# A change to a kernel

A Trainium2 kernel in raw Bass. Each change is traced through the code before it is run; then its result is given, and at the end why.

## The inputs

From the reference program:

~~~python
D_MODEL = 1024
BATCH = 1
SEQ = 1024
DEPTH = 1
SSM_GROUP = 16
SSM_GROUPS = 32
SSM_WIDTH = SSM_GROUP * SSM_GROUPS
SSM_STATE = 64
HEAD_DIM = 64
HEADS_PER_GROUP = 8
ATTN_PATTERNS = ((128, 1), (512, 4), (2048, 16))
N_ATTN_GROUPS = 3
ATTN_WIDTH = HEADS_PER_GROUP * HEAD_DIM
QKV_WIDTH = N_ATTN_GROUPS * ATTN_WIDTH
QBLK = 128
IN_WIDTH = SSM_WIDTH + 3 * QKV_WIDTH + 2 * D_MODEL
SPLIT_POINTS = (SSM_WIDTH, SSM_WIDTH + QKV_WIDTH, SSM_WIDTH + 2 * QKV_WIDTH,
                SSM_WIDTH + 3 * QKV_WIDTH, SSM_WIDTH + 3 * QKV_WIDTH + D_MODEL)
N_EXPERTS = 64
TOP_K = 8
N_EXPERT_GROUPS = 8
TOPK_GROUPS = 4
EXPERT_HIDDEN = 256
SHARED_HIDDEN = 256
ROUTED_SCALE = 2.5
DISPATCH_BLK = 128
LN_EPS = 1e-5
DEEPNORM_ALPHA = (2 * DEPTH) ** 0.25
DEEPNORM_BETA = (8 * DEPTH) ** -0.25
kernel_name = "s5_dilated_attn_gated_moe_deepnorm"
~~~

The reference program's inputs, by name, type and shape:

~~~text
x: float32 [1, 1024, 1024]
w_in: float32 [1, 1024, 7168]
b_in: float32 [1, 7168]
ssm_lam_re: float32 [1, 32, 64]
ssm_lam_im: float32 [1, 32, 64]
ssm_log_dt: float32 [1, 32]
ssm_b_re: float32 [1, 32, 64, 16]
ssm_b_im: float32 [1, 32, 64, 16]
ssm_c_re: float32 [1, 32, 16, 64]
ssm_c_im: float32 [1, 32, 16, 64]
ssm_d: float32 [1, 32, 16]
w_glu: float32 [1, 512, 512]
w_br_ssm: float32 [1, 512, 1024]
w_br_attn: float32 [1, 512, 1024]
w_out: float32 [1, 1024, 1024]
ln1_g: float32 [1, 1024]
ln1_b: float32 [1, 1024]
router_w: float32 [1, 1024, 64]
router_bias: float32 [1, 64]
exp_w_gate: float32 [1, 64, 1024, 256]
exp_w_up: float32 [1, 64, 1024, 256]
exp_w_down: float32 [1, 64, 256, 1024]
sh_w_gate: float32 [1, 1024, 256]
sh_w_up: float32 [1, 1024, 256]
sh_w_down: float32 [1, 256, 1024]
ln2_g: float32 [1, 1024]
ln2_b: float32 [1, 1024]
~~~

## The kernel

This version passes the check below. Parts that the changes do not touch are left out, as marked.

~~~python
from contextlib import ExitStack
import numpy as np
import concourse.bass as bass
from concourse import mybir
F32 = mybir.dt.float32
F32R = mybir.dt.float32r
BF16 = mybir.dt.bfloat16
FP16 = mybir.dt.float16
I32 = mybir.dt.int32
ALU = mybir.AluOpType
ACT = mybir.ActivationFunctionType
AX = mybir.AxisListType
P = 128
# ... lines 14 to 16 left out
NT = L // P
SSM_W, SSM_C, SSM_G, SSM_N = 512, 16, 32, 64
PAIRS = SSM_G // 2
T = 8
NCH = L // T
KP0 = (T - 1) * SSM_C
NG, NH, DH = 3, 8, 64
HP = NH // 2
# ... lines 25 to 38 left out
class Chain:
    def __init__(self, eng, sem):
        self.eng, self.sem, self.base, self.n = eng, sem, 0, 0
# ... lines 42 to 49 left out
    def loop(self, i, per_turn):
        self.before, self.n, self.per_turn = self.base + self.n, 0, per_turn
        self.base = self.before + i * per_turn
# ... lines 53 to 55 left out
def mm3(eng, out, lh, ll, rh, rl, first, last):
    eng.matmul(out, lh, rh, start=first, stop=False, skip_group_check=True)
# ... lines 58 to 67 left out
    def sb(self, name, shape, dt=F32):
        return self.stack.enter_context(self.nc.sbuf_tensor(name, shape, dt))
    def ps(self, name, shape, dt=F32):
        return self.stack.enter_context(self.nc.psum_tensor(name, shape, dt))
    def sem(self, name):
        self.sems.append(self.nc.alloc_semaphore(name))
        return self.sems[-1]
# ... lines 75 to 83 left out
        ch = Chain(pool, chain_sem)
# ... lines 85 to 90 left out
        ch(pool.iota(odd, pattern=[[-1, P]], base=0, channel_multiplier=1, allow_small_or_imprecise_dtypes=True))
# ... lines 92 to 97 left out
        ch(pool.affine_select(out=band, in_=band, compare_op=ALU.is_ge, fill=-NEG, base=0,
                              pattern=[[1, 2 * P]], channel_multiplier=-1))
        ch(pool.affine_select(out=pair, in_=pair, compare_op=ALU.is_ge, fill=-NEG, base=0,
                              pattern=[[-1, P]], channel_multiplier=1))
        ch.sync()
        ch(pool.affine_select(out=band, in_=band, compare_op=ALU.is_ge, fill=-NEG, base=P,
                              pattern=[[-1, 2 * P]], channel_multiplier=1))
# ... lines 105 to 107 left out
def s5_parameters(pool, sem, t, out):
    ch = Chain(pool, sem)
# ... lines 110 to 141 left out
    for part in (6.28125, 1.9350051879882812e-3, 3.0199159819e-7):
# ... lines 143 to 178 left out
    while half < T:
        now, new = slice(1, half + 1), slice(half + 1, 2 * half + 1)
# ... lines 181 to 189 left out
    for j in range(T):
        ch(pool.tensor_copy(out["rpow_re"][:, :, j], pr[:, :, T - 1 - j]))
        ch(pool.tensor_copy(out["rpow_im"][:, :, j], pi[:, :, T - 1 - j]))
    for j, (src, sign) in enumerate(((pr, 1.0), (pr, 1.0), (pi, 1.0), (pi, -1.0))):
        ch(pool.tensor_scalar(out["scan_fac"][:, j // 2, (j % 2) * PAIRS:(j % 2 + 1) * PAIRS],
                              src[:, :, T], sign, 0.0, ALU.mult, ALU.add))
    ch.sync()
class FirstWeights:
    RAW, WR, TURNS = 3, 2, NG * HP
# ... lines 199 to 203 left out
        self.qk_raw, self.both = by_k(self.raw[:, 0:1024]), self.raw[:, 1024:2048].rearrange("p (a b) -> p a b", a=4)
# ... lines 205 to 218 left out
            sp.dma_start(self.v_raw[:, n, :], self.w_d[:, n, C_V:C_V + 512]).then_inc(self.ld_v[n], 16)
    def split_hi(self, act):
        act.wait_ge(self.ld_qk, 16)
        act.activation(self.q_hi, self.qk_raw, ACT.Copy, scale=-LO).then_inc(self.hi_made, 1)
    def split_lo(self, dve):
        dve.wait_ge(self.hi_made, 1)
        dve.scalar_tensor_tensor(out=self.q_lo, in0=self.qk_raw, scalar=-LO, in1=self.q_hi.bitcast(F32),
                                 op0=ALU.mult, op1=ALU.subtract).then_inc(self.lo_made, 1)
def mixer_input(nc, m, cst, io, xT_hi, xT_lo, keep, scr, first):
    with ExitStack() as stack:
        a = Memory(nc, stack)
        x_tok = keep["x_tok"]
        RAW, WR = 4, 2
        k_resp = a.sb("k_resp", [SSM_C, SSM_G, P])
        w_raw = first.raw[:, :].rearrange("p (j n) -> p j n", j=RAW)
        w_hi, w_lo = (t[:, :].rearrange("p (j n) -> p j n", j=WR) for t in (first.hi, first.lo))
        bias_u = a.sb("bias_u", [P, SSM_W])
        bias_rows = a.sb("bias_rows", [NB_COL, P])
        u_tok = keep["u_tok"]
        lam_rows = a.sb("lam_rows", [PAIRS, 3, P])
        dt_rows = a.sb("dt_rows", [PAIRS, 2])
        lam_raw = a.sb("lam_raw", [P, 3, PAIRS])
        b_raw = a.sb("b_raw", [P, 2, PAIRS, SSM_C])
        b_bar = a.sb("b_bar", [P, 2, PAIRS, SSM_C])
        c_rows = a.sb("c_rows", [P, 2, 2, P])
        c_col = a.sb("c_col", [P, 2, PAIRS, SSM_C])
        c_pow = a.sb("c_pow", [P, 2, PAIRS, T + 1, SSM_C])
        prod = [keep["ut_all"][:, :], keep["states"][:, :, :, :].rearrange("p r a k -> p (r a k)")]
        scratch = a.sb("lam_scratch", [P, 24, PAIRS])
        scratch_w = a.sb("pow_scratch", [P, 4, PAIRS * T // 2])
        bits = a.sb("lam_bits", [P, PAIRS], I32)
        rden = a.sb("rden", [P, PAIRS])
        par = {n: a.sb("s5_" + n, [P, PAIRS, w]) for n, w in
               (("pow_re", T + 1), ("pow_im", T + 1), ("rpow_re", T), ("rpow_im", T))}
        par |= {n: a.sb("s5_" + n, [P, PAIRS]) for n in ("fac_re", "fac_im")}
        par["scan_fac"] = keep["scan_fac"]
# ... lines 255 to 261 stand in the diff
        d_row = a.sb("d_row", [SSM_C, SSM_G, SSM_C])
        ps_x = a.ps("ps_x", [P, 4, 512])
        ps_u = a.ps("ps_u", [P, NT // 2, 2, 256])
        ld_x = [a.sem(f"ld_x{j}") for j in range(NT)]
        ld_dt, dt_ready, ld_lam, lam_copied = (a.sem(n) for n in ("ld_dt", "dt_ready", "ld_lam", "lam_copied"))
        ld_w = [a.sem(f"ld_uw{j}") for j in range(RAW)]
        ld_par, ld_bias = a.sem("ld_par"), a.sem("ld_bias")
        x_turned, x_hi_made, x_lo_made = a.sem("x_turned"), a.sem("x_hi_made"), a.sem("x_lo_made")
        p_turned, p_copied = a.sem("p_turned"), a.sem("p_copied")
        w_hi_made, w_lo_made, w_used = a.sem("uw_hi_made"), a.sem("uw_lo_made"), a.sem("uw_used")
        u_done, u_evac = a.sem("u_done"), a.sem("u_evac")
# ... lines 273 to 278 stand in the diff
        ident = cst["ident"]
        x_d = io["x"][0].rearrange("(p s) d -> p s d", s=NT)
        w_d = io["w_in"][0].rearrange("(q k) n -> q k n", k=KD)
        b_row = io["b_in"]
# ... lines 283 to 289 stand in the diff
        LATER = {0: (8,), 1: (9,), 2: (10,), 3: (11,), 4: (12,), 5: (13, 14), 6: (15,)}
        def split_hi(act, n):
            act.wait_ge(ld_w[n % RAW], 16 * (n // RAW + 1))
            half, k = divmod(n - WR, KD)
            if k == KD - 1 and half >= 0:
                act.wait_ge(u_done, 4 * (half + 1))
            elif half >= 0:
                act.wait_ge(w_used, (KD - 1) * half + k + 1)
            act.activation(w_hi[:, n % WR, :], w_raw[:, n % RAW, :], ACT.Copy).then_inc(w_hi_made, 1)
        def s5_inputs(dve, ch):
            dve.wait_ge(fac_ready, 1)
            dve.wait_ge(ld_par, 16 * (2 + 8 + 1))
            fr, fi = (par[n][:, :].unsqueeze(2).broadcast_to((P, PAIRS, SSM_C)) for n in ("fac_re", "fac_im"))
            pb = [prod[j][:, 0:PAIRS * SSM_C].rearrange("p (a c) -> p a c", c=SSM_C) for j in range(2)]
            for part, op in enumerate((ALU.subtract, ALU.add)):
                ch(dve.tensor_tensor(pb[0], b_raw[:, part, :, :], fr, ALU.mult))
                ch.do(dve.tensor_tensor(pb[1], b_raw[:, 1 - part, :, :], fi, ALU.mult))
                ch.do(dve.tensor_tensor(b_bar[:, part, :, :], pb[0], pb[1], op))
        def s5_outputs(dve, ch, step):
            W4 = (P, PAIRS, T + 1, SSM_C)
            pp = [prod[j][:, 0:PAIRS * (T + 1) * SSM_C].rearrange("p (a t c) -> p a t c", t=T + 1, c=SSM_C) for j in range(2)]
            cc = [c_col[:, j, :, :].unsqueeze(2).broadcast_to(W4) for j in range(2)]
            power = [par[n][:, :, :].unsqueeze(3).broadcast_to(W4) for n in ("pow_re", "pow_im")]
            part, step = divmod(step, 3)
            if step < 2:
                if (part, step) == (0, 0):
                    dve.wait_ge(p_copied, N_PAR)
                    dve.wait_ge(pow_ready, 1)
                ch.do(dve.tensor_tensor(pp[step], cc[step], power[(step + part) % 2], ALU.mult))
            elif part == 0:
                ch.do(dve.tensor_tensor(c_pow[:, 0], pp[0], pp[1], ALU.subtract))
            else:
                ch.do(dve.scalar_tensor_tensor(out=c_pow[:, 1], in0=pp[0], scalar=-1.0, in1=pp[1],
                                               op0=ALU.mult, op1=ALU.subtract))
                dve.sem_inc(cpow_ready, 1)
        with nc.Block() as block:
            @block.sync
            def _(sp):
# ... lines 328 to 330 left out
                    sp.dma_start(w_raw[:, n % RAW, :], w_d[:, n % KD, 0:SSM_W]).then_inc(ld_w[n % RAW], 16)
                for s in range(NT):
                    sp.dma_start(x_tok[:, s, :], x_d[:, s, :]).then_inc(ld_x[s], 16)
                    if 2 <= s < 2 + RAW:
                        load_w(s - 2)
                for n in range(RAW, 2 * RAW - 1):
                    load_w(n)
                for j, n in enumerate(("ssm_b_re", "ssm_b_im")):
                    sp.dma_start(b_raw[:, j, :, :], io[n][0].rearrange("(a g) n c -> (g n) a c", g=2)).then_inc(ld_par, 16)
                for j, n in enumerate(("ssm_c_re", "ssm_c_im")):
                    for half in range(2):
                        for g in range(2):
                            sp.dma_start(c_rows[:, j, half, SSM_N * g:SSM_N * g + SSM_N],
                                         io[n][0, 16 * half + g:16 * half + 16:2].rearrange("a c n -> a c n")).then_inc(ld_par, 16)
                sp.dma_start(d_row[:, :, :], io["ssm_d"].rearrange("o g c -> o (g c)").broadcast_to((SSM_C, SSM_G * SSM_C))
                             .rearrange("p (g c) -> p g c", c=SSM_C)).then_inc(ld_par, 16)
                sp.dma_start(bias_u[:, :], b_row[:, 0:SSM_W].broadcast_to((P, SSM_W))).then_inc(ld_bias, 16)
                for n in range(2 * RAW - 1, 2 * KD):
                    load_w(n)
                sp.wait_ge(w_lo_made, 2 * KD)
                first.load(sp)
                sp.wait_ge(zero_ready, 1)
                sp.dma_start(scr["k_pad"][:, :, 0:KP0], zeros[0:SSM_C, 0:KP0].unsqueeze(1).broadcast_to((SSM_C, SSM_G, KP0))).then_inc(stored, 16)
                for g2 in range(2):
                    rows = slice(64 * g2, 64 * g2 + 64)
                    sp.dma_start(scr["c_op"][rows, :, P * (1 - g2):P * (1 - g2) + P], zeros[rows, :].unsqueeze(1).broadcast_to((64, 2 * PAIRS, P))
                                 ).then_inc(stored, 16)
                sp.wait_ge(cpow_ready, 1)
                for g2 in range(2):
                    rows = slice(64 * g2, 64 * g2 + 64)
                    sp.dma_start(scr["c_op"][rows, :, P * g2:P * g2 + P],
                                 c_pow[rows, :, :, 1:T + 1, :].rearrange("p r a t c -> p (r a) (t c)")).then_inc(stored, 16)
                sp.wait_ge(kd_ready, 1)
                sp.dma_start(scr["k_pad"][:, :, KP0:KP0 + P], k_resp[:, :, :]).then_inc(first.k_pad_stored, 16)
                sp.wait_ge(stored, 16 * 5)
            @block.gpsimd
# ... lines 367 to 373 stand in the diff
                     "fac_ready": fac_ready, "pow_ready": pow_ready, "wide": [scratch_w[:, n, :] for n in range(4)]}
                s5_parameters(pool, pool_ch, t, par)
                pool.sem_inc(par_ready, 1)
                with pool.Fori(0, TURNS) as it:
                    pool.wait_ge(copied_u, it + 1)
                    pool.tensor_copy(keep["ut_all"][:, bass.ds(it * 512, 512)],
                                     ut_stage[:, :, :].rearrange("p a b -> p (a b)")).then_inc(ut_kept, 1)
            @block.tensor
            def _(pe):
                pe.wait_ge(cst["ident_ready"], 1)
                def turn_x(n):
                    s, h = n // 2, n % 2
                    pe.wait_ge(ld_x[s], 16)
                    if n >= 4:
                        pe.wait_ge(x_hi_made, n - 3)
                        pe.wait_ge(x_lo_made, n - 3)
                    for j in range(4):
                        ins = pe.transpose(ps_x[:, n % 4, P * j:P * j + P],
                                           x_tok[:, s, 4 * h + j:D:KD], ident[:, :])
                    ins.then_inc(x_turned, 1)
                for n in range(NT):
                    turn_x(n)
                    if n == 1:
                        pe.wait_ge(ld_lam, 16 * 3)
                        pe.wait_ge(dt_ready, 1)
                        pe.transpose(ps_bias[:, 0:NB_COL], bias_rows[:, :], ident[0:NB_COL, 0:NB_COL])
                        for j in range(3):
                            ins = pe.transpose(ps_lam[:, 32 * j:32 * j + PAIRS], lam_rows[:, j, :], ident[0:PAIRS, 0:PAIRS])
                        ins.then_inc(p_turned, 1)
                pe.wait_ge(lam_copied, 4)
                for n in range(2 * KD):
                    half, k = divmod(n, KD)
                    pe.wait_ge(w_lo_made, n + 1)
                    if k == 0:
                        pe.wait_ge(x_hi_made, NT * (half + 1))
                        pe.wait_ge(x_lo_made, NT * (half + 1))
                    for s in range(4 * half, 4 * half + 4):
                        if half and k == 0:
                            pe.wait_ge(u_evac, s - 3)
                        ins = mm3(pe, ps_u[:, s % 4, :, :].rearrange("p a b -> p (a b)"), xT_hi[:, k, s:L:NT], xT_lo[:, k, s:L:NT],
                                  w_hi[:, n % WR, :], w_lo[:, n % WR, :], k == 0, k == KD - 1)
                        if k == KD - 1:
                            ins.then_inc(u_done, 1)
                        elif s % 4 == 3:
                            ins.then_inc(w_used, 1)
                    for m in LATER.get(n, ()):
                        turn_x(m)
                    if n == KD:
                        pe.wait_ge(ld_par, 16 * (2 + 8 + 1))
                        for j in range(4):
                            ins = pe.transpose(ps_x[:, 2, P * j:P * j + P], c_rows[:, j // 2, j % 2, :], ident[:, :])
# ... lines 425 to 432 stand in the diff
                        ins = pe.transpose(ps_wt[:, j // 2, j % 2, :], w_stage[:, j // 2, j % 2, :], ident[:, :])
                    ins.then_inc(turned, 1)
# ... lines 435 to 443 stand in the diff
                    pe.wait_ge(copied_w, it + 1)
                    pe.wait_ge(v_copied, it)
                    for j in range(2):
                        for part in range(2):
                            for g2 in range(2):
                                ins = pe.matmul(ps_v[64 * g2:64 * g2 + 64, j, part, :],
                                                wt_stage[:, j, part, 64 * g2:64 * g2 + 64],
                                                ut_stage[:, 2 * j + g2, :],
                                                start=True, stop=True)
                    ins.then_inc(v_done, 1)
            @block.scalar
            def _(act):
                act.dma_start(dt_rows[:, :], io["ssm_log_dt"][0].rearrange("(a g) -> a g", g=2)).then_inc(ld_dt, 16)
                act.dma_start(bias_rows[:, :], b_row[0].rearrange("(c p) -> c p", p=P)).then_inc(ld_lam, 16)
                act.dma_start(lam_rows[:, 0, :], io["ssm_lam_re"][0].rearrange("(a g) n -> a (g n)", g=2)).then_inc(ld_lam, 16)
                act.dma_start(lam_rows[:, 1, :], io["ssm_lam_im"][0].rearrange("(a g) n -> a (g n)", g=2)).then_inc(ld_lam, 16)
                act.wait_ge(ld_dt, 16)
                act.activation(lam_rows[:, 2, :].rearrange("a (g n) -> a g n", g=2),
                               dt_rows[:, :].unsqueeze(2).broadcast_to((PAIRS, 2, SSM_N)), ACT.Copy).then_inc(dt_ready, 1)
                def high(n):
                    act.wait_ge(x_turned, n + 1)
                    s, h = n // 2, n % 2
                    act.activation(xT_hi[:, 4 * h:4 * h + 4, s:L:NT],
                                   ps_x[:, n % 4, :].rearrange("p (k t) -> p k t", k=4), ACT.Copy).then_inc(x_hi_made, 1)
                for n in range(NT):
                    high(n)
                    if n == 1:
                        act.wait_ge(p_turned, 1)
                        for j in range(3):
                            act.activation(lam_raw[:, j, :], ps_lam[:, 32 * j:32 * j + PAIRS], ACT.Copy).then_inc(lam_copied, 1)
                        act.activation(keep["bias_T"][:, :], ps_bias[:, 0:NB_COL], ACT.Copy).then_inc(lam_copied, 1)
                    if n == 5:
                        for k in range(WR):
                            split_hi(act, k)
                for n in range(WR, 2 * KD):
                    split_hi(act, n)
                    for m in LATER.get(n - WR, ()):
                        high(m)
                    if n == KD + 1:
                        act.wait_ge(p_turned, 2)
                        for j in range(4):
                            act.activation(c_col[:, j // 2, 8 * (j % 2):8 * (j % 2) + 8, :],
# ... lines 486 to 499 stand in the diff
                def split_lo(n):
                    dve.wait_ge(w_hi_made, n + 1)
                    dve.tensor_tensor(w_lo[:, n % WR, :], w_raw[:, n % RAW, :], w_hi[:, n % WR, :].bitcast(F32),
                                      ALU.subtract).then_inc(w_lo_made, 1)
                def evacuate(s):
                    dve.wait_ge(u_done, s + 1)
                    dve.tensor_tensor(u_tok[:, s, :], ps_u[:, s % 4, :, :].rearrange("p a b -> p (a b)"), bias_u[:, :],
                                      ALU.add).then_inc(u_evac, 1)
                def low(n):
                    dve.wait_ge(x_hi_made, n + 1)
                    s, h = n // 2, n % 2
                    dve.tensor_tensor(xT_lo[:, 4 * h:4 * h + 4, s:L:NT], ps_x[:, n % 4, :].rearrange("p (k t) -> p k t", k=4),
                                      xT_hi[:, 4 * h:4 * h + 4, s:L:NT].bitcast(F32), ALU.subtract).then_inc(x_lo_made, 1)
                for n in range(NT):
                    low(n)
                    if n == 5:
                        for k in range(WR):
                            split_lo(k)
                for n in range(WR, 2 * KD):
                    if n == KD + 1:
                        dve.wait_ge(ld_bias, 16)
                        for s in range(2):
                            evacuate(s)
                    split_lo(n)
                    for m in LATER.get(n - WR, ()):
                        low(m)
                    if n == KD - 2:
                        dve.wait_ge(den_ready, 1)
                        dve.reciprocal(rden[:, :], scratch[:, 11, :]).then_inc(rden_ready, 1)
                    if n == KD + 1:
                        for s in range(2, 4):
                            evacuate(s)
                    if n == KD + 1:
                        s5_inputs(dve, ch)
                    if n > KD + 1:
                        s5_outputs(dve, ch, n - KD - 2)
# ... lines 536 to 542 stand in the diff
                        dve.wait_ge(turned, it)
                    J = (P, 2, T, SSM_C)
                    for n, (w, part) in enumerate((("re", 0), ("im", 1), ("re", 1), ("im", 0))):
                        ins = dve.tensor_tensor(w_prod[:, n, :, :].rearrange("p j (s c) -> p j s c", s=T),
# ... lines 547 to 561 stand in the diff
                def keep_states(it):
                    dve.wait_ge(v_done, it + 1)
                    dve.tensor_copy(keep["states"][:, :, bass.ds(2 * it, 2), 1:NCH + 1],
# ... lines 565 to 571 stand in the diff
                keep_states(TURNS - 1)
                dve.wait_ge(u_done, NT)
                first.split_lo(dve)
                dve.wait_ge(k_copied, TURNS)
                eye = ident[0:SSM_C, 0:SSM_C].unsqueeze(1).broadcast_to((SSM_C, SSM_G, SSM_C))
                ch.do(dve.tensor_tensor(d_row[:, :, :], d_row[:, :, :], eye, ALU.mult))
                dve.tensor_tensor(k_resp[:, :, 0:SSM_C], k_resp[:, :, 0:SSM_C], d_row[:, :, :],
                                  ALU.add).then_inc(kd_ready, 1)
class LateBuffers:
    def __init__(self, nc):
        with ExitStack() as stack:
            t = Memory(nc, stack)
            both = lambda name, k, n=P: [t.sb(f"{name}_{part}", [P, k, n], F32R) for part in ("hi", "lo")]
            self.sig = t.sb("m_sig", [P, 2, L])
            ba = both("m_ba", 4)
            b_raw = t.sb("m_b_raw", [P, 2, 4, P])
            t.sb("late_gap", [P, 96])
            gs_raw = t.sb("m_gs_raw", [P, KD, P])
            bs = both("m_bs", 4)
            gs = both("m_gs", KD)
            ga_raw = t.sb("m_ga_raw", [P, KD, P])
            self.y2 = both("y2", 4, L)
            ya_hi = t.sb("ya_hi", [P, 4, L], F32R)
            ga = both("m_ga", KD)
            self.ya = [ya_hi, t.sb("ya_lo", [P, 4, L], F32R)]
            self.bias = t.sb("m_bias", [P, 2])
            self.hi, self.lo = ([t_[part] for t_ in (gs, ga, bs, ba)] for part in range(2))
            self.raw = [gs_raw[:, :, :], ga_raw[:, :, :], b_raw[:, 0, :, :], b_raw[:, 1, :, :]]
        self.y_att = [self.sig[:, w, :].rearrange("p (s c) -> p s c", s=NT) for w in range(2)]
        self.glu_hi = self.at(nc, 70016, "glu_hi", [P, 4, SSM_W], F32R)
        self.glu_lo = self.at(nc, 78208, "glu_lo", [P, 4, SSM_W], F32R)
        raw = [self.at(nc, 63872, "glu_raw", [P, 3, SSM_W]), self.at(nc, 94592, "glu_raw_last", [P, 1, SSM_W])]
        self.glu_raw = [raw[k // 3][:, k % 3, :] for k in range(4)]
        self.prev = self.at(nc, 96640, "att_prev", [P, 2, NT // 2, NG - 1, 2 * ROW])
        self.wts = self.at(nc, 105088, "att_wts", [P, 2, 112])
    def at(self, nc, offset, name, shape, dt=F32):
# ... lines 608 to 611 left out
def attention(nc, m, cst, io, xT_hi, xT_lo, keep, scr, first, late, merged):
    with ExitStack() as stack:
        a = Memory(nc, stack)
        RAW, WR = 3, 2
        NBLK, NU, TURNS = 8, 16, NG * HP
# ... lines 617 to 621 left out
        qk_raw = first.qk_raw
        qk_hi = [first.q_hi, a.sb("k_w_hi", [P, KD, P], F32R)[:, :, :]]
        qk_lo = [first.q_lo, a.sb("k_w_lo", [P, KD, P], F32R)[:, :, :]]
        w_raw = first.v_raw
# ... lines 626 to 628 left out
        v_cur = keep["u_tok"]
        both = first.both
        probs, probs_T = both[:, 0:2, :], both[:, 2:4, :]
        k_first = first.k_first
# ... lines 633 to 636 left out
        ld_vw, ld_bv, v_done = first.ld_v, a.sem("ld_bv"), a.sem("v_done")
        ld_qk, ld_k0 = first.ld_qk, first.ld_k0
        vw_hi_made, vw_lo_made, vw_used, v_evac = a.sem("vw_hi_made"), a.sem("vw_lo_made"), a.sem("vw_used"), a.sem("v_evac")
        qk_hi_made, qk_lo_made = first.hi_made, first.lo_made
# ... lines 641 to 653 left out
        y_raw, y_tok, y_T = keep["ut_all"], keep["u_tok"], merged[:, 0:4, :]
        HALVES = 2 * HP
        s5_op = first.v_raw[:, :, :].rearrange("p a b -> p (a b)").rearrange("p (j n) -> p j n", j=2)
# ... lines 657 to 661 left out
        rows_of = lambda h2: slice(64 * h2, 64 * h2 + 64)
# ... lines 663 to 674 left out
        def block_cols(g, blk, before=False):
            at = 256 * (blk % 4) + P * (blk // 4) if g == 1 else P * blk
            return slice(at - P, at + P) if before else slice(at, at + P)
# ... lines 678 to 702 left out
        def act_split_v(act, n):
# ... lines 704 to 709 left out
            act.activation(w_hi[:, n % WR, :], w_raw[:, n % RAW, :], ACT.Copy).then_inc(vw_hi_made, 1)
# ... lines 711 to 746 left out
        def sp_load_qk(sp, n):
            sp.wait_ge(qk_lo_made, n if n > 2 else 1)
            sp.dma_start(qk_raw, first.columns(n)).then_inc(ld_qk, 16)
        def sp_store(sp, g, hp, half):
            cols = slice(2 * ROW * hp, 2 * ROW * hp + 2 * ROW)
# ... lines 752 to 760 left out
        def sp_turn(sp, h):
            for half in range(2):
                n = 2 * h + 4 + half
                if n < 2 * TURNS:
# ... lines 765 to 770 left out
        def act_split(act, n):
# ... lines 772 to 778 left out
            act.activation(qk_hi[which], raw_of(n), ACT.Copy, scale=1.0 if which else -LO).then_inc(qk_hi_made, 1)
# ... lines 780 to 805 left out
        def act_high(act, h, which, half):
# ... lines 807 to 810 left out
            if n == 4:
                act.wait_ge(first.k_pad_stored, 16)
# ... lines 813 to 872 left out
        def projected(h, u):
            turn, step = (h + 2, u + EARLY - NU) if u + EARLY >= NU else (h + 1, u + EARLY)
            return (turn, step) if turn < TURNS else None
        def pe_units(pe, g):
            last = GU * (g + 1)
            for w in range(GU * g, last):
# ... lines 879 to 885 left out
                if h == TURNS - 1 and u >= 8:
# ... lines 887 to 891 left out
            more = g + 1 < NG
            if more:
# ... lines 894 to 896 left out
            if more:
# ... lines 898 to 923 left out
        def dve_units(dve, g, chw):
            for w in range(GU * g, GU * (g + 1) + 2):
# ... lines 926 to 940 left out
                if own and h + 1 < TURNS:
# ... lines 942 to 945 left out
                    if u == 9 and h + 2 < TURNS:
                        dve_split(dve, 2 * h + 4)
                    if u == 9 and h + 2 == TURNS:
                        split_lo(dve, 0, 1)
                if own and h + 1 == TURNS and u in (11, 12, 13, 14):
                    dve_glu(dve, u - 11)
                if own and h + 1 == TURNS and u == 15:
                    split_lo(dve, 1, 1)
                if own and h % HP == HP - 1 and h + 1 < TURNS and u in (5, 8):
# ... lines 955 to 962 left out
        def act_turned(act, w):
# ... lines 964 to 967 left out
            act.activation(probs_T[:, 0, 0:n], ps_st[:, 2, 0:n], ACT.Copy).then_inc(tc_even, 1)
        def act_units(act, g):
            for w in range(GU * g, GU * (g + 1) + 1):
# ... lines 971 to 979 left out
                if own and h + 1 < TURNS:
# ... lines 981 to 984 left out
                    if u == 8 and h + 2 < TURNS:
                        act_split(act, 2 * h + 4)
                    if u == 8 and h + 2 == TURNS:
                        act.wait_ge(proj_done, 4 * (TURNS - 1) + 2)
                        split_hi(act, 0, 1)
                if own and h + 1 == TURNS and u in (10, 11, 12, 13):
                    act_glu(act, u - 10)
                if own and h + 1 == TURNS and u == 14:
                    split_hi(act, 1, 1)
                if own and h % HP == HP - 1 and h + 1 < TURNS and u in (4, 7):
# ... lines 995 to 1017 left out
        def sp_expand_k(sp):
            sp.wait_ge(first.k_pad_stored, 16)
            for t in range(T):
                sp.dma_start(scr["k_op"][SSM_C * t:SSM_C * t + SSM_C, :, :],
                             scr["k_pad"][:, :, KP0 - SSM_C * t:KP0 - SSM_C * t + P]).then_inc(kop_made, 16)
        def sp_load_op(sp, p):
            if p == 0:
                sp.wait_ge(kop_made, 16 * T)
# ... lines 1026 to 1117 left out
        bank = lambda b: ps_all[:, b, :]
        four = lambda b: ps_all[:, b, :].rearrange("p (c t) -> p c t", c=4)
        part = lambda t, n: t[:, n % 4, 512 * (n // 4):512 * (n // 4) + 512]
        half = lambda h: slice(512 * h, 512 * h + 512)
        tokens_of_head = lambda t, hp, f: t[:, hp, half(f)]
        w_in = io["w_in"][0].rearrange("(q k) n -> q k n", k=KD)
        src = (lambda j: w_in[:, :, bass.ds(C_GS + P * j, P)], lambda j: w_in[:, :, bass.ds(C_GA + P * j, P)],
               lambda j: io["w_br_ssm"][0].rearrange("(c p) n -> p c n", p=P)[:, :, bass.ds(P * j, P)],
               lambda j: io["w_br_attn"][0].rearrange("(c p) n -> p c n", p=P)[:, :, bass.ds(P * j, P)])
        def sp_last_group(sp):
# ... lines 1128 to 1131 left out
            for w in range(GU):
                if w in (1, 9, 17, 25):
                    sp_load_qk(sp, 2 * TURNS - 4 + w // 8)
                if w == LATE - 15:
                    sp.wait_ge(qk_lo_made, 2 * TURNS)
# ... lines 1137 to 1139 left out
                if w == LATE:
                    sp.wait_ge(proj_done, 4 * TURNS)
                    sp.wait_ge(s_ready, NU * (TURNS - 1))
# ... lines 1143 to 1159 left out
        def act_glu(act, k):
            if k == 0:
                act.wait_ge(ld_glu, 64)
            act.activation(late.glu_hi[:, k, :], late.glu_raw[k], ACT.Copy).then_inc(glu_hi_made, 1)
# ... lines 1164 to 1188 left out
        def turns(eng, turn):
            with eng.Fori(1, KD - 1) as j:
# ... lines 1191 to 1197 left out
        def pe_turn(pe, j, more):
# ... lines 1199 to 1262 left out
        def split_hi(act, w, n):
            act.wait_ge(ld_m[w], 16 * n)
            act.activation(hi[w][:, :, :], raw[w], ACT.Copy).then_inc(hi_made[w], 1)
# ... lines 1266 to 1271 left out
        def act_turn(act, j, more):
            act.wait_ge(gate_bias_ready, j + 1)
            for w in range(4):
# ... lines 1275 to 1278 left out
                if more:
                    act.wait_ge(done[w], 2 * j + 2)
                    split_hi(act, w, j + 2)
        def act_heads(act, i):
            hp = LAST_ORDER[i]
            for f in range(2):
                act.wait_ge(ya_turned, 2 * i + f + 1)
                act.activation(tokens_of_head(ya_hi, hp, f), bank(f), ACT.Copy).then_inc(ya_hi_made, 1)
        def act_tail(act):
# ... lines 1288 to 1290 left out
            for s in range(NT):
                act.activation(y_tok[:, s, :].rearrange("p (g c) -> p g c", c=SSM_C),
                               y_raw.rearrange("p (g t c) -> p t g c", t=T, c=SSM_C)[:, s], ACT.Gelu_apprx_tanh).then_inc(gelu_made, 1)
            act.wait_ge(s_ready, GU * NG)
            act.wait_ge(s5_done, PAIRS)
            for s in range(NT):
                act.wait_ge(y_turned, s + 1)
                act.activation(tile(y_hi, s), four(s % 4), ACT.Copy).then_inc(y_hi_made, 1)
            for n in range(12):
# ... lines 1300 to 1305 left out
                if n >= 4:
# ... lines 1307 to 1309 left out
                    act.activation(part(y_hi, n - 4), part(y_T, n - 4), ACT.Copy).then_inc(y2_hi_made, 1)
# ... lines 1311 to 1327 left out
        def dve_products(dve, j, more):
            whole = merged[:, bass.ds(j, 1), :].rearrange("p o t -> p (o t)")
            slots = lambda h: bank(h).rearrange("p (s t) -> p s t", s=4)
            dve.wait_ge(sig_made[0], 2 * j + 2)
            for h in range(2):
                dve.wait_ge(done[2], 2 * j + h + 1)
                out = merged[:, bass.ds(j, 1), :].rearrange("p o (t s) -> p (o s) t", s=NT)[:, 4 * h:4 * h + 4, :]
                dve.tensor_tensor(out, slots(BANK[2] + h), by_slot(sig[:, 0, :], h), ALU.mult).then_inc(prod_made, 1)
            if more:
# ... lines 1337 to 1344 left out
            if more:
                split_lo(dve, 3, j + 2)
        def dve_turn(dve, j, more):
            for w in range(2):
                if more:
                    split_lo(dve, w, j + 2)
            dve_products(dve, j, more)
# ... lines 1352 to 1376 left out
        with nc.Block() as block:
# ... lines 1378 to 1422 left out
            def _(dve):
                chw = Chain(dve, wts_sem)
                b_q = keep["bias_T"][:, C_Q // P:C_Q // P + TURNS]
# ... lines 1426 to 1434 left out
                for g in range(NG):
                    first = 2 * KD * g
                    for n in range(first + (WR if g else 0), first + KD + 1):
# ... lines 1438 to 1440 left out
                    dve_split_v(dve, first + KD + 1)
                    for blk in range(2, 4):
                        dve_evacuate_v(dve, g, blk)
                    for n in range(first + KD + 2, first + 2 * KD):
# ... lines 1445 to 1450 left out
            def _(pool):
# ... lines 1452 to 1459 left out
                with pool.Fori(2, NCH + 1) as k:
                    ch.loop(k - 2, 4)
                    now = lambda lo, hi: st[:, lo:hi, bass.ds(k, 1)]
                    before = st[:, :, bass.ds(k - 1, 1)].rearrange("p a o -> p (a o)").unsqueeze(1).broadcast_to((P, 2, 2 * PAIRS))
# ... lines 1464 to 1475 left out
                with pool.Fori(1, KD) as j:
                    pool.wait_ge(sig_made[0], 2 * j)
                    pool.wait_ge(sig_made[1], 2 * j)
                    pool.tensor_copy(late.bias[:, :].unsqueeze(2), gate_bias[:, :, bass.ds(j, 1)]).then_inc(gate_bias_ready, 1)
# ... lines 1480 to 1483 left out
class ItemRows:
    def __init__(self, m, merged, scr):
# ... lines 1486 to 1490 left out
        with ExitStack() as first:
            early = Memory(m.nc, first)
# ... lines 1493 to 1512 left out
    def write_patterns(self, pool, ch):
        rest = slice(1, 2)
# ... lines 1515 to 1526 left out
        for q in range(4):
            rows = slice(REST * q, REST * q + REST)
# ... lines 1529 to 1535 left out
    def gather(self, pool, n, j):
        self.hold(pool, self.idx_made, n + 1)
        for c, x in enumerate((self.x_main[j], self.x_rest[j])):
            pool.indirect_dma_start(out=x, out_offset=None, in_=self.x_rows[c],
                                    in_offset=bass.IndirectOffsetOnAxis(ap=self.idx[j][:, c:c + 1], axis=0)).then_inc(self.gathered[j], 16)
    def select(self, dve, chi, n):
        e = dve.value_load(self.item_e[0:1, bass.ds(n, 1)], min_val=0, max_val=NE - 1)
        chi.do(dve.tensor_tensor(self.place[:, :], self.pos_m[:, :, bass.ds(e, 1)].rearrange("p s o -> p (s o)"),
                                 self.item_base[:, bass.ds(n, 1)].broadcast_to((P, NT)), ALU.subtract))
        dve.tensor_copy(self.info[:, :, 3:6], self.gates[:, :, bass.ds(e, 1), :].rearrange("p s o c -> p s (o c)"))
# ... lines 1546 to 1568 left out
def project_and_route(nc, m, cst, io, merged, it, scr):
    with ExitStack() as stack:
# ... lines 1571 to 1579 left out
        rows = lambda s: x_in[slot_of[s]]
# ... lines 1581 to 1651 left out
        with nc.Block() as block:
# ... lines 1653 to 1747 left out
            def _(pe):
# ... lines 1749 to 1766 left out
                def logits(half):
# ... lines 1768 to 1771 left out
                    cols = slice(512 * half, 512 * half + 512)
# ... lines 1773 to 1776 left out
                def gate_up(n, which=(0, 1)):
                    c, cols = n // 2, slice(512 * (n % 2), 512 * (n % 2) + 512)
# ... lines 1779 to 1789 left out
                def down(s):
                    if s >= 2:
                        pe.wait_ge(acc_ready, s - 1)
                    tile = slice(P * SHARES[s], P * SHARES[s] + P)
# ... lines 1794 to 1840 left out
                for n, w in ((0, None), (1, base_w)):
                    cols = slice(P * n, P * n + P)
# ... lines 1843 to 1854 left out
            def _(act):
                for j in range(KD):
                    act.activation(tiles_of(act_hi[:, j, :]), tokens_of(merged[:, j, :]), ACT.Copy).then_inc(mh, 1)
                    act.wait_ge(ld_w[j % 2], 16 * (j // 2 + 1))
                    act.activation(w_hi[:, j, :], w_raw[:, j % 2, :], ACT.Copy).then_inc(wh, 1)
                act.wait_ge(ld_r, 16)
                act.activation(r_hi[:, :, :], r_raw[:, :, :], ACT.Copy).then_inc(r_hi_made, 1)
                act.wait_ge(eps_ready, 1)
                def statistics(s):
# ... lines 1864 to 1866 left out
                    act.activation(junk[:, :], rows(s), ACT.Copy, accum_out=cell(s, SUM)).then_inc(summed, 1)
                    act.wait_ge(summed, s + 1)
                    act.activation(cell(s, NEG_MEAN), cell(s, SUM), ACT.Copy, scale=-1.0 / D).then_inc(centred, 1)
# ... lines 1870 to 1873 left out
                def rows_hi(s):
                    for n in (2 * s, 2 * s + 1):
# ... lines 1876 to 1878 left out
                        act.activation(act_hi[:, 4 * (n % 2):4 * (n % 2) + 4, P * s:P * s + P],
                                       ps_t[:, n % 2, :].rearrange("p (k t) -> p k t", k=4), ACT.Copy).then_inc(x_hi_made, 1)
                def split_hi(w, out, src, sem):
                    act.wait_ge(sem, 16)
                    act.activation(out, src, ACT.Copy).then_inc(sh_hi_made, 1)
# ... lines 1884 to 1900 left out
                act.activation(logits_T[:, 0:512], ps_l[0:NE, 0, :], ACT.Copy).then_inc(logits_copied, 1)
# ... lines 1902 to 1904 left out
                act.activation(logits_T[:, 512:1024], ps_l[0:NE, 1, :], ACT.Copy).then_inc(logits_copied, 1)
# ... lines 1906 to 1909 left out
                for n in range(4):
# ... lines 1911 to 1917 left out
                    act.activation(h_hi[:, n // 2, 512 * (n % 2):512 * (n % 2) + 512], h[:, :], ACT.Copy).then_inc(h_hi_made, 1)
            @block.vector
            def _(dve):
# ... lines 1921 to 1984 left out
                def share(n):
# ... lines 1986 to 1991 left out
                    cols = slice(512 * (n % 2), 512 * (n % 2) + 512)
# ... lines 1993 to 2087 left out
def load_weights(sp, io, it, n, j, which):
    e = sp.value_load(it.item_e[0:1, bass.ds(n, 1)], min_val=0, max_val=NE - 1)
    src = [io["exp_w_gate"][0].rearrange("e (q k) n -> q e (k n)", k=KD), io["exp_w_up"][0].rearrange("e (q k) n -> q e (k n)", k=KD)]
    for w in range(2):
        if w in which:
            sp.dma_start(it.raw[j][w].unsqueeze(1), src[w][:, bass.ds(e, 1), :]).then_inc(it.ld[j][w], 16)
    down = it.raw[j][2].rearrange("p (c n) -> p c n", c=2)
    if 2 in which:
        sp.dma_start(down.unsqueeze(1), io["exp_w_down"][0].rearrange("e (c p) n -> p e c n", p=P)[:, bass.ds(e, 1), :, :]).then_inc(it.ld[j][2], 16)
def experts(nc, m, cst, io, scr, it, ln2, merged, out):
    with ExitStack() as stack:
# ... lines 2099 to 2134 left out
        with nc.Block() as block:
            @block.sync
            def _(sp):
                def load(n, j):
                    e = sp.value_load(it.item_e[0:1, bass.ds(n, 1)], min_val=0, max_val=NE - 1)
                    for w in range(3):
# ... lines 2141 to 2145 left out
                        if w == DOWN:
                            sp.dma_start(d3(raw[j][w]).unsqueeze(1), src[w][:, bass.ds(e, 1), :, :]).then_inc(ld[j][w], 16)
                        else:
                            sp.dma_start(raw[j][w].unsqueeze(1), src[w][:, bass.ds(e, 1), :]).then_inc(ld[j][w], 16)
                loops = sp.value_load(it.loops[0:1, 0:1], min_val=NE // 2 - 1, max_val=57)
                with sp.Fori(1, loops + 1) as i:
# ... lines 2152 to 2160 left out
            def _(pool):
                def hold(sem, value):
                    it.hold(pool, sem, value)
                def turn(n, j, ahead1, ahead2, pair):
# ... lines 2165 to 2168 left out
                    for c, y in ((1, y_rest[j]), (0, y_main[j])):
                        hold(y_evac, 3 * n + (1 if c else 3))
                        pool.indirect_dma_start(out=acc_rows[c], out_offset=bass.IndirectOffsetOnAxis(ap=out_idx[j][:, c:c + 1], axis=0),
# ... lines 2172 to 2175 left out
                with pool.Fori(0, loops) as i:
# ... lines 2177 to 2183 left out
            def _(pe):
# ... lines 2185 to 2193 left out
                def turn(n, j, ahead1, ahead2, pair):
# ... lines 2195 to 2220 left out
                    for half in range(2):
                        cols = slice(512 * half, 512 * half + 512)
# ... lines 2223 to 2228 left out
                with pe.Fori(0, loops) as i:
# ... lines 2230 to 2234 left out
            def _(act):
                def split_hi(j, uses):
                    act.wait_ge(ld[j][DOWN], 16 * uses)
                    for piece in range(2):
                        act.activation(piece_of(hi[j], piece), piece_of(raw[j][DOWN], piece), ACT.Copy).then_inc(hi_made, 1)
                def rows(n):
                    for b in (0, 2):
                        act.wait_ge(turned, 3 * n + b + 1)
                        out, in_ = rows_piece(b)
                        act.activation(out, in_, ACT.Copy).then_inc(x_by_act, 1)
                def turn(n, j, ahead1, ahead2, pair):
# ... lines 2246 to 2256 left out
                    act.activation(y_rest[j][:, :], ps_y[:, 2, 0:QD], ACT.Copy, scale=gate[j][:, 1:2]).then_inc(y_evac, 1)
                    for half in range(2):
                        act.wait_ge(y_done, 3 * n + half + 2)
                        act.activation(y_main[j][:, 512 * half:512 * half + 512], ps_y[:, half, :], ACT.Copy,
# ... lines 2261 to 2264 left out
                with act.Fori(0, loops) as i:
# ... lines 2266 to 2271 left out
            def _(dve):
# ... lines 2273 to 2312 left out
                with dve.Fori(0, loops) as i:
                    chi.loop(i, 14)
# ... lines 2315 to 2320 left out
class OutputNorm:
    def __init__(self, m, merged, junk, scr, ln2, out):
        self.rows, self.junk, self.ln2 = merged, junk, ln2
# ... lines 2324 to 2340 left out
    def statistics(self, act):
        part, rows, junk = self.part, self.rows, self.junk
        act.wait_ge(self.eps_ready, 1)
        def total(s):
# ... lines 2345 to 2347 left out
            act.activation(junk, rows[:, s, :], ACT.Copy, accum_out=part(s, self.SUM)).then_inc(self.summed, 1)
        def centre(s):
            act.wait_ge(self.summed, s)
            act.activation(part(s, self.NEG_MEAN), part(s, self.SUM), ACT.Copy, scale=-1.0 / D).then_inc(self.centred, 1)
# ... lines 2352 to 2369 left out
        part, rows, ln2 = self.part, self.rows, self.ln2
        ch = Chain(dve, self.dve_sem)
# ... lines 2372 to 2390 left out
def hybrid_layer(nc, io, scr, out):
    with ExitStack() as stack:
# ... lines 2393 to 2395 left out
        with ExitStack() as mixer:
            a = Memory(nc, mixer)
            keep = {"bias_T": a.sb("bias_T", [P, NB_COL]), "ut_all": merged[:, 0:4, :].rearrange("p a b -> p (a b)")}
            keep["u_tok"] = merged[:, 4:8, :].rearrange("p a (b c) -> p (a b) c", b=2)
            keep["x_tok"] = merged[:, :, :]
            with ExitStack() as branches:
# ... lines 2402 to 2406 left out
                with ExitStack() as opening:
                    o = Memory(nc, opening)
                    first = FirstWeights(o, io)
                    mixer_input(nc, o, cst, io, xT_hi, xT_lo, keep, scr, first)
                    attention(nc, o, cst, io, xT_hi, xT_lo, keep, scr, first, late, merged)
        it = ItemRows(m, merged, scr)
# ... lines 2413 to 2415 left out
def kernel(**inputs):
# ... lines 2417 to 2420 left out
    for name, value in inputs.items():
        arr = np.ascontiguousarray(value)
        arrays["in_" + name] = arr
        io[name] = nc.dram_tensor("in_" + name, arr.shape, mybir.dt.from_np(arr.dtype), kind="ExternalInput").ap()
    out = nc.dram_tensor("out_0", (1, L, D), F32, kind="ExternalOutput").ap()
    scr = {"c_op": nc.dram_tensor("scr_c_op", (P, 2 * PAIRS, 2 * P), F32).ap(),
           "k_op": nc.dram_tensor("scr_k_op", (P, SSM_G, P), F32).ap(),
           "k_pad": nc.dram_tensor("scr_k_pad", (SSM_C, SSM_G, KP0 + P), F32).ap(),
# ... lines 2429 to 2435 left out
~~~

## The check

Each version is built for the chip and then run in the instruction-level simulator with its race detector on. The run must end, and the outputs must be finite and agree with the reference within bounds. A version can fail by a data race, a semaphore race, a deadlock, NaN or inf, wrong values, a read of memory that it has not written, or a refusal by the build. The simulator fills memory that was never written with NaN and refuses most reads of bytes that still belong to an earlier tile.

## Change 1, to the kernel above

~~~diff
--- before.py
+++ after.py
@@ -255,7 +255,6 @@
         u_stage = a.sb("u_stage", [P, 4, P])
         w_stage = a.sb("w_stage", [P, 2, 2, P])
         w_prod = a.sb("w_prod", [P, 4, 2, P])
-        b_pad = a.sb("b_pad", [P, 4, 2, SSM_C])
         ut_stage = a.sb("ut_stage", [P, 4, P])
         wt_stage = a.sb("wt_stage", [P, 2, 2, P])
         zeros = a.sb("k_zeros", [P, P])
@@ -273,6 +272,7 @@
         den_ready, rden_ready, fac_ready, pow_ready, par_ready = (a.sem(n) for n in ("den_ready", "rden_ready", "fac_ready", "pow_ready", "par_ready"))
         pool_ch, dve_ch = a.sem("mi_pool_ch"), a.sem("mi_dve_ch")
         cpow_ready, zero_ready = a.sem("cpow_ready"), a.sem("zero_ready")
+        ordered = a.sem("s5_ordered")
         staged, turned, copied_u, copied_w = a.sem("s5_staged"), a.sem("s5_turned"), a.sem("s5_ut"), a.sem("s5_wt")
         k_done, k_copied, v_done, v_copied = a.sem("s5_k"), a.sem("s5_kc"), a.sem("s5_v"), a.sem("s5_vc")
         ut_kept, stored, kd_ready = a.sem("s5_ut_kept"), a.sem("mi_stored"), a.sem("kd_ready")
@@ -283,7 +283,7 @@
         TURNS = SSM_G // 4
         ps_ut = ps_u[:, 0].rearrange("p a (b c) -> p (a b) c", b=2)
         ps_wt = ps_u[:, 1].rearrange("p a (b c) -> p a b c", b=2)
-        ps_k = ps_u[:, 2].rearrange("p a (b c) -> p (a b) c", b=2)
+        ps_k = ps_x[:, 0:2, 0:2 * P].rearrange("p r (j c) -> p r j c", j=2)
         ps_v = ps_u[:, 3].rearrange("p a (b c) -> p a b c", b=2)
         ps_bias, ps_lam = ps_u[:, 2, 0, :], ps_u[:, 3, 0, :]
         N_PAR = 4
@@ -367,7 +367,6 @@
             def _(pool):
                 cst["write"](pool)
                 pool.memset(zeros[:, :], 0.0).then_inc(zero_ready, 1)
-                pool.memset(b_pad[:, :, :, :], 0.0).then_inc(zero_ready, 1)
                 pool.wait_ge(lam_copied, 4)
                 t = {"raw": lam_raw, "scratch": scratch, "bits": bits, "rden": rden,
                      "den_ready": den_ready, "rden_ready": rden_ready,
@@ -425,8 +424,9 @@
                         ins.then_inc(p_turned, 1)
                 pe.wait_ge(u_evac, NT)
                 pe.wait_ge(cpow_ready, 1)
-                with pe.Fori(0, TURNS) as it:
+                for it in range(TURNS):
                     pe.wait_ge(staged, it + 1)
+                    pe.wait_ge(ordered, it + 1)
                     for g in range(4):
                         pe.transpose(ps_ut[:, g, :], u_stage[:, g, :], ident[:, :])
                     for j in range(4):
@@ -435,9 +435,10 @@
                     pe.wait_ge(k_copied, it)
                     for g in range(4):
                         for part in range(2):
-                            rhs = c_pow[:, part, bass.ds(2 * it + g // 2, 1), 0:T, :]
-                            ins = pe.matmul(ps_k[0:SSM_C, g, :], b_pad[:, g, part, :],
-                                            rhs.rearrange("p o t c -> p (o t c)"),
+                            rows = slice(SSM_N * (g % 2), SSM_N * (g % 2) + SSM_N)
+                            rhs = c_pow[rows, part, 2 * it + g // 2, 0:T, :]
+                            ins = pe.matmul(ps_k[0:SSM_C, g % 2, g // 2, :], b_bar[rows, part, 2 * it + g // 2, :],
+                                            rhs.rearrange("p t c -> p (t c)"),
                                             start=(part == 0), stop=(part == 1))
                     ins.then_inc(k_done, 1)
                     pe.wait_ge(copied_u, it + 1)
@@ -486,14 +487,24 @@
                                            ps_x[:, 2, P * j:P * j + P].rearrange("p (a c) -> p a c", c=SSM_C), ACT.Copy).then_inc(p_copied, 1)
                 act.wait_ge(u_done, NT)
                 first.split_hi(act)
-                with act.Fori(0, TURNS) as it:
+                act.wait_ge(u_evac, NT)
+                def order(it):
+                    act.activation(u_stage[:, :, :].rearrange("p g (s c) -> p g s c", s=T),
+                                   u_tok[:, :, bass.ds(64 * it, 64)].rearrange("p s (g c) -> p g s c", g=4), ACT.Copy).then_inc(ordered, 1)
+                def responses(it, more):
                     act.wait_ge(turned, it + 1)
+                    if more:
+                        order(it + 1)
                     act.wait_ge(ut_kept, it)
                     act.wait_ge(v_done, it)
                     act.activation(ut_stage[:, :, :], ps_ut, ACT.Copy).then_inc(copied_u, 1)
                     act.activation(wt_stage[:, :, :, :], ps_wt, ACT.Copy).then_inc(copied_w, 1)
                     act.wait_ge(k_done, it + 1)
-                    act.activation(k_resp[:, bass.ds(4 * it, 4), :], ps_k[0:SSM_C, :, :], ACT.Copy).then_inc(k_copied, 1)
+                    act.activation(k_resp[:, bass.ds(4 * it, 4), :].rearrange("p (j r) c -> p r j c", r=2), ps_k[0:SSM_C], ACT.Copy).then_inc(k_copied, 1)
+                order(0)
+                with act.Fori(0, TURNS - 1) as it:
+                    responses(it, True)
+                responses(TURNS - 1, False)
             @block.vector
             def _(dve):
                 ch = Chain(dve, dve_ch)
@@ -536,7 +547,6 @@
                 for s in range(4, NT):
                     evacuate(s)
                 dve.wait_ge(u_evac, NT)
-                dve.wait_ge(zero_ready, 2)
                 dve.wait_ge(par_ready, 1)
                 def stage(it, first=False):
                     if not first:
@@ -547,15 +557,6 @@
                                                 par["rpow_" + w][:, bass.ds(2 * it, 2), :].unsqueeze(3).broadcast_to(J),
                                                 b_bar[:, part, bass.ds(2 * it, 2), :].unsqueeze(2).broadcast_to(J), ALU.mult)
                     ch(ins)
-                    ch(dve.tensor_copy(u_stage[:, :, :].rearrange("p g (s c) -> p g s c", s=T),
-                                       u_tok[:, :, bass.ds(64 * it, 64)].rearrange("p s (g c) -> p g s c", g=4)))
-                    if not first:
-                        dve.wait_ge(k_done, it)
-                    for r in range(2):
-                        rows = slice(64 * r, 64 * r + 64)
-                        ins = dve.tensor_scalar(b_pad[rows, r:4:2, :, :],
-                                                b_bar[rows, :, bass.ds(2 * it, 2), :].rearrange("p r a c -> p a r c"), 1.0, None, ALU.mult)
-                    ch(ins)
                     ch.sync()
                     dve.tensor_tensor(w_stage[:, :, 0, :], w_prod[:, 0, :, :], w_prod[:, 1, :, :], ALU.subtract)
                     dve.tensor_tensor(w_stage[:, :, 1, :], w_prod[:, 2, :, :], w_prod[:, 3, :, :], ALU.add).then_inc(staged, 1)
@@ -565,7 +566,7 @@
                                     ps_v.rearrange("p a r k -> p r a k")).then_inc(v_copied, 1)
                 stage(0, first=True)
                 with dve.Fori(0, TURNS - 1) as it:
-                    ch.loop(it, 3)
+                    ch.loop(it, 1)
                     stage(it + 1)
                     keep_states(it)
                 ch.end_loop(TURNS - 1)
~~~

### Trace

1. The hunks in order.
- `b_pad` is removed from SBUF.
- New semaphore `ordered`.
- `ps_k` moves from bank 2 of `ps_u` to banks 0 and 1 of `ps_x`, shape [P, r=2, j=2, 128].
- The GpSimd memset of `b_pad` goes, with its increment of `zero_ready`.
- The PE loop becomes a Python loop and gains `pe.wait_ge(ordered, it + 1)`.
- The k matmuls read 64 rows of `b_bar` and `c_pow` directly and write `ps_k[0:16, g % 2, g // 2, :]`.
- ScalarE takes over the copy `u_tok` to `u_stage` as `order`, and the `k_resp` copy is permuted.
- VectorE loses `wait_ge(zero_ready, 2)`.
- `stage` loses the `u_stage` copy, `wait_ge(k_done, it)` and the `b_pad` writes.
- `ch.loop(it, 3)` becomes `ch.loop(it, 1)`.

2. Semaphore counts. `zero_ready` now has one increment, from the `zeros` memset. The only printed wait left is `sp.wait_ge(zero_ready, 1)`, which it meets. Before the change `stage` called `ch(...)` three times, matching `per_turn` 3. One `ch(ins)` remains, matching 1. `TURNS` is 8, and `ordered` rises once in `order(0)` and once in each of seven loop trips, so it reaches 8, which PE asks for at it = 7.

3. `u_stage`, now written by ScalarE. Are its inputs ready? `act.wait_ge(u_evac, NT)` precedes `order(0)`, and `evacuate` increments `u_evac` on each of the eight writes of `u_tok`. Can `order(it + 1)` overwrite `u_stage` under the transposes of trip it? It follows `act.wait_ge(turned, it + 1)`, and `turned` rides on the last transpose of the trip. The Trainium skill page "TensorE: Matmul & The Clock Gate" states that matmuls start and end in program order, so that increment covers the four `ps_ut` transposes. PE then reads after `wait_ge(ordered, it + 1)`. Columns run from 0..63 at it = 0 to 448..511 at it = 7, inside 512. Both sides have shape [128, 4, 8, 16].

4. `ps_ut` and `ps_wt` against ScalarE's reads. PE's transposes of trip it + 1 need `ordered >= it + 2` and `staged >= it + 2`. `order(it + 1)` is issued before the copies out of `ps_ut` and `ps_wt` of trip it, so `ordered` does not protect them. Does anything else? PE runs `wait_ge(copied_u, it + 1)` and `wait_ge(copied_w, it + 1)` inside trip it, ahead of the v matmuls. The next trip's transposes come after both waits, which closes it.

5. Deadlock. Trip 0: ScalarE does `order(0)`, VectorE does `stage(0)`, PE transposes and sets `turned` = 1. ScalarE does `order(1)` and the two copies. PE does the k matmuls (`k_copied >= 0`) and the v matmuls. Trip 4: PE needs `staged >= 5`, given after `turned >= 4`; ScalarE needs `ut_kept >= 4` and `v_done >= 4`, both from trip 3. Trip 7: `responses(7, False)` brings `k_copied` to 8, which `dve.wait_ge(k_copied, TURNS)` needs. No cycle appears.

6. The new read of `b_bar` by PE. VectorE writes it in `s5_inputs` through `ch.do`. The later `s5_outputs` steps also go through the chain and end in `dve.sem_inc(cpow_ready, 1)`. PE waits `cpow_ready >= 1` and `staged >= 1`. `staged` is attached to an engine instruction that follows `ch.sync()` on products that read `b_bar`. The body of `ch.do` is left out. The printed route from the writes through the chain to `staged` and on to PE orders the read. All 128 partitions are written, since `b_bar[:, part, :, :]` is the destination.

7. The removed `dve.wait_ge(k_done, it)`. It guarded `b_pad`, which is gone; `b_bar` and `c_pow` are not written in the loop. Did it order anything else? `w_stage` is guarded by `dve.wait_ge(turned, it)`. `w_prod` is rewritten in stage it + 1 after `turned >= it + 1`. PE gives that only after `staged >= it + 1`, so the last reader of `w_prod` has completed. For the first reader, the skill page "PSUM — Partial Sum Buffer" calls the VectorE queue strict FIFO, and its output `w_stage[:, :, 0, :]` relied on that same increment. The wait carried nothing further.

8. The k matmul operands. For it = 0: g = 0 uses rows 0..63, pair 0; g = 1 rows 64..127, pair 0; g = 2 rows 0..63, pair 1; g = 3 rows 64..127, pair 1. At it = 7 the pairs are 14 and 15, below `PAIRS` = 16. The stationary operand is [64, 16] fp32 and the moving one [64, 128]; `(t c)` merges because t steps 16 elements. Both start at the same partition, 0 or 64, which the tensor engine page lists among the legal tile positions. The output starts at partition 0 with 16 partitions. The old `b_pad[rows, r:4:2]` held group g's values on rows 64·(g % 2), pair g // 2. With zeros elsewhere the old product equals the new 64-row contraction.

9. Row tiles and banks. The PSUM page warns that different row tiles must not write one bank together. Rows 0..63 write `ps_x` bank 0 and rows 64..127 write bank 1, because the bank index is `g % 2`. Do neighbours on PE share these banks? The transposes and v matmuls of the loop use `ps_u` banks 0, 1 and 3, so none does.

10. Accumulation bits. In bank 0, g = 0 runs `start=True` then its accumulating matmul on columns 0..127. g = 1 goes to bank 1. g = 2 then starts on columns 128..255 and clears bits only, after group 0 has closed. Data survives and no two groups are open in one bank.

11. Earlier users of `ps_x` banks 0 and 1. The last are `turn_x(12)` and `turn_x(13)`, read by `high` on ScalarE and `low` on VectorE. PE passes `wait_ge(x_hi_made, 16)` and `wait_ge(x_lo_made, 16)` at n = 8, long before the loop. Inside the loop `pe.wait_ge(k_copied, it)` holds the matmuls until the previous copy is done, and `act.wait_ge(k_done, it + 1)` holds the copy. `k_done` rides on g = 3, part 1, the last in program order, and order of completion holds across row tiles according to step 3's page. VectorE reads only `ps_v` in the loop, a different bank.

12. The copy to `k_resp`. The view `p (j r) c -> p r j c` sends element (r, j) to group 4·it + 2j + r. The matmul put g at r = g % 2, j = g // 2, so 2j + r = g. All 256 columns read per bank were written on partitions 0..15. Shapes are [16, 2, 2, 128] on both sides, with a register offset only on the SBUF side.

13. Space. Removing `b_pad` frees 512 bytes per partition. `LateBuffers.at` uses fixed offsets 63872 to 105088, and allocations of `mixer_input` after `b_pad` shift down. Those buffers are used in `attention`, in a later block, after the stack of `mixer_input` has closed. The body of `at` is left out.

14. Weighing. No step reached a fault. The riskiest new access is the pair of 64-row matmuls from different row tiles, closed by the bank index `g % 2` in `ps_k[0:SSM_C, g % 2, g // 2, :]`. Next is the rewrite of `u_stage`, closed by `act.wait_ge(turned, it + 1)`. The forecast is that this version passes.

Verdict before the run: it passes the check (chance of passing: 85 in 100).

### Result

The version passed the check. It also gave the right result on a Trainium2 chip.

## Why change 1 passed

A near version failed with a data race:

~~~text
PsumBankConflict: PSUM bank conflict (core 0): PE WRITE(ps_u) and the earlier PE WRITE(ps_u) both use PSUM bank 6, partitions 0-31, and nothing orders them: the earlier instruction is PE instruction #274 and engine PE is only synchronized with PE instructions through #264. PSUM collision: two Tensor Engine matmuls from different row tiles (stationary operands at SBUF partitions 0 and 64, tiling mode 64x32) write the same PSUM bank quadrant (partitions 0-15 and 0-15) without ordering. The PE array runs different row tiles of one tiling mode concurrently; on trn2 this is NRT error 1004 (PSUM_COLLISION) at 4 or more fp32 columns per matmul and silently wrong sums at 1-2 columns.
[cut]
~~~

From that version to this one:

~~~diff
--- before.py
+++ after.py
@@ -284,5 +284,5 @@
         ps_ut = ps_u[:, 0].rearrange("p a (b c) -> p (a b) c", b=2)
         ps_wt = ps_u[:, 1].rearrange("p a (b c) -> p a b c", b=2)
-        ps_k = ps_u[:, 2].rearrange("p a (b c) -> p (a b) c", b=2)
+        ps_k = ps_x[:, 0:2, 0:2 * P].rearrange("p r (j c) -> p r j c", j=2)
         ps_v = ps_u[:, 3].rearrange("p a (b c) -> p a b c", b=2)
         ps_bias, ps_lam = ps_u[:, 2, 0, :], ps_u[:, 3, 0, :]
@@ -438,5 +438,5 @@
                             rows = slice(SSM_N * (g % 2), SSM_N * (g % 2) + SSM_N)
                             rhs = c_pow[rows, part, 2 * it + g // 2, 0:T, :]
-                            ins = pe.matmul(ps_k[0:SSM_C, g, :], b_bar[rows, part, 2 * it + g // 2, :],
+                            ins = pe.matmul(ps_k[0:SSM_C, g % 2, g // 2, :], b_bar[rows, part, 2 * it + g // 2, :],
                                             rhs.rearrange("p t c -> p (t c)"),
                                             start=(part == 0), stop=(part == 1))
@@ -501,5 +501,5 @@
                     act.activation(wt_stage[:, :, :, :], ps_wt, ACT.Copy).then_inc(copied_w, 1)
                     act.wait_ge(k_done, it + 1)
-                    act.activation(k_resp[:, bass.ds(4 * it, 4), :], ps_k[0:SSM_C, :, :], ACT.Copy).then_inc(k_copied, 1)
+                    act.activation(k_resp[:, bass.ds(4 * it, 4), :].rearrange("p (j r) c -> p r j c", r=2), ps_k[0:SSM_C], ACT.Copy).then_inc(k_copied, 1)
                 order(0)
                 with act.Fori(0, TURNS - 1) as it:
~~~

The weak place is the k matmuls. With `b_pad` gone they contract over 64 rows, `rows = slice(SSM_N * (g % 2), SSM_N * (g % 2) + SSM_N)`, so even g uses partition 0 and odd g partition 64: two row tiles. The deciding rule comes from the Trainium skill page "PSUM — Partial Sum Buffer": different row tiles may not write one bank at the same time, and software must keep them apart. The message states the same rule.

The near version kept `ps_k = ps_u[:, 2]` and wrote `ps_k[0:SSM_C, g, :]`. All four groups landed on partitions 0-15 of one bank, bank 6 in the message, with no semaphore between them. The message names stationary operands at partitions 0 and 64; the pair is likely g = 0, part 1 (#274) and g = 1, part 0. At 128 columns the message predicts error 1004 on trn2 (chip run not shown).

The kernel before the change used the same bank safely, because `b_pad[:, g, part, :]` spanned all 128 partitions, a single row tile.

This version takes `ps_x[:, 0:2, 0:2 * P]` and indexes `ps_k[0:SSM_C, g % 2, g // 2, :]`, so each row tile has its own bank. The view `p (j r) c -> p r j c` returns group 2j + r = g to `k_resp`.

The trace in hindsight. The forecast was right. Step 9 decided it: it cited the row-tile rule and found the bank index `g % 2`, the lines that separate this version from the failing one. Step 12 closed the matching permutation. 

Step 6 rested on the left-out body of `ch.do`, and step 2's count of one chain increment per trip assumed the left-out `Chain` methods. Step 13 rested on the left-out body of `at`. The race detector's pass and the right result on the chip settle these three doubts for the runs made, along with the legality of the 64-row operands in step 8.

To carry over. When a change shrinks a matmul's contraction from 128 partitions to slices starting at 0 and 64, check that matmuls of one tiling mode from different slices write different PSUM banks or quadrants, or have a wait or an explicit drain between them. Then check that the copy out follows the new layout.
